# A change to a kernel

A Trainium2 kernel in raw Bass. Each change is traced through the code before it is run; then its result is given, and at the end why.

## The inputs

From the reference program:

~~~python
D_MODEL = 1024
BATCH = 1
SEQ = 256
DEPTH = 2
HEAD_DIM = 64
NSA_HEADS = 8
NSA_KV_HEADS = 2
NSA_GROUP = NSA_HEADS // NSA_KV_HEADS
MOBA_HEADS = 8
MIX_WIDTH = (NSA_HEADS + MOBA_HEADS) * HEAD_DIM
ROT_DIM = HEAD_DIM // 4
ROPE_THETA = 500000.0
CMP_LEN = 32
CMP_STRIDE = 16
CMP_HIDDEN = 256
SLC_BLOCK = 64
SLC_TOPN = 16
WINDOW = 512
MOBA_BLOCK = 256
MOBA_TOPK = 3
Q_BLOCK = 128
SLC_CHUNK = 128
MOBA_CHUNK = 32
D_FF = 2816
EPS = 1e-6
NEG = -1e30
FORCE_BONUS = 1e4
NSA_Q_COLS = NSA_HEADS * HEAD_DIM
NSA_KV_COLS = 3 * 2 * NSA_KV_HEADS * HEAD_DIM
NSA_GATE_COLS = NSA_HEADS * 3
MOBA_COLS = 3 * MOBA_HEADS * HEAD_DIM
IN_COLS = NSA_Q_COLS + NSA_KV_COLS + NSA_GATE_COLS + MOBA_COLS
A_HEADS = 8
IDX_HEADS = 4
IDX_DIM = 64
TOPK_MAX = 256
B_HEADS = 4
B_VDIM = 2 * HEAD_DIM
D_A = A_HEADS * HEAD_DIM
D_B = B_HEADS * B_VDIM
FFN_HIDDEN = -(-8 * D_MODEL // (3 * 256)) * 256
ROPE_THETA_2 = 10000.0
DENSE_Q_BLOCK = 128
SPARSE_Q_BLOCK = 32
POS_OFFSET_MAX = 4096
def setup_inputs(seed=0):
    out = dict(first_inputs(seed))
    for name, value in second_inputs(seed + 1).items():
        if name != "x":
            out[name + "_2"] = value
    return out
def setup_inputs(seed=0):
    import zlib
    import numpy as np
    out = dict(_drawn_inputs(seed))
    spreads = {}
    factors = {'pos_ck': 4.485,
     'norm_ffn2': 2.704,
     'a_q_norm_2': 8.0,
     'a_k_norm_2': 8.0,
     'idx_k_norm_2': 3.909,
     'b_q_norm_2': 6.398,
     'b_k_norm_2': 6.788,
     'b_subln_2': 3.718,
     'ffn_norm_2': 2.725}
    for name, (base, spread) in spreads.items():
        noise = np.random.default_rng([zlib.crc32(name.encode()), seed]).standard_normal(out[name].shape)
        drawn = base * np.exp(spread * noise) if base else spread * noise
        out[name] = __import__('jax').numpy.asarray(drawn.astype(out[name].dtype))
    for name, factor in factors.items():
        out[name] = (out[name] * factor).astype(out[name].dtype)
    return out
~~~

## The kernel

This version passes the check below. Parts that the changes do not touch are left out, as marked.

~~~python
import math
from contextlib import ExitStack
import concourse.bass as bass
from concourse import mybir
import numpy as np
ALU = mybir.AluOpType
ACT = mybir.ActivationFunctionType
AX = mybir.AxisListType
F32 = mybir.dt.float32
F32R = mybir.dt.float32r
I32 = mybir.dt.int32
P = 128
# ... lines 13 to 15 left out
KC = DM // P
# ... lines 17 to 24 left out
SLOTS = 4
UNIT = 2048
# ... lines 27 to 40 left out
P2_UP = P2_WIN + 2 * len(WIN2)
# ... lines 42 to 44 left out
GAIN_FFN1, GAIN_MIX, GAIN_FFN2, GAIN_ATTN, GAIN_FFN, GAIN_FINAL = (2 * KC * k for k in range(6))
# ... lines 46 to 68 left out
def build(nc, I, out):
    L = DEPTH
    with ExitStack() as ctx:
        def sb(name, shape, dt=F32):
            return ctx.enter_context(nc.sbuf_tensor(name, shape, dt))
        def sem(name):
            return ctx.enter_context(nc.semaphore(name))
        raw = sb("raw", [P, SLOTS, UNIT])
        w_hi = sb("w_hi", [P, SLOTS, UNIT], F32R)
        w_lo = sb("w_lo", [P, SLOTS, UNIT], F32R)
# ... lines 79 to 81 left out
        aT_hi, aT_lo = aT[:, 0], aT[:, 1]
# ... lines 83 to 110 left out
        ident = sb("ident", [P, P])
# ... lines 112 to 117 left out
        gain_cols = sb("gain_cols", [P, 88])
# ... lines 119 to 169 left out
        ps = ctx.enter_context(nc.psum_tensor("ps", [P, 8, 512], F32))
        loaded = [sem(f"loaded{s}") for s in range(SLOTS)]
        units_hi = sem("units_hi")
        units_split = sem("units_split")
        units_used = sem("units_used")
        rope_loaded = sem("rope_loaded")
        x_loaded = [sem(f"x_loaded{k}") for k in range(4)]
# ... lines 177 to 180 left out
        setup_loaded = sem("setup_loaded")
        final_gain_loaded = sem("final_gain_loaded")
        params1_loaded = sem("params1_loaded")
        params2_loaded = sem("params2_loaded")
        bias_loaded = sem("bias_loaded")
# ... lines 186 to 193 stand in the diff
        squares = sem("squares")
        mean_sq = sem("mean_sq")
        roots = sem("roots")
        rstd_ready = sem("rstd_ready")
        xn_ready = sem("xn_ready")
        stage_T = sem("stage_T")
        stage_hi = sem("stage_hi")
        stage_ready = sem("stage_ready")
# ... lines 202 to 307 left out
        ITEM2 = [8, 10, 0, 2, 4, 6, 11, 13, 15, 17]
        TBANK2 = [4, 5, 6, 7, 6, 7, 7, 7, 7, 7]
        NEGATED1, NEGATED2 = (6, 9, 10), (4, 5, 8, 9)
        PARTS = ((0, 0), (0, 1), (1, 0), (1, 1))
        FIRST_PARTS = ((0, 0), (1, 0), (0, 1), (1, 1))
# ... lines 313 to 318 stand in the diff
        UP_BANKS = ((4, 5), (0, 1), (6, 7), (2, 3))
        STAGE_BANKS_YB = (None, 6, None, 7)
        STAGE_BANKS_UP = (4, 6, 5, 7)
        HEAD_NORMS = ((0, 1792, 64, 2), (1, 1860, 32, 3), (2, 2372, 48, 4), (3, 0, 0, 0), (5, 512, 16, 1))
        relu = xn[:, :, 0:384]
# ... lines 324 to 332 left out
        def _(sp):
            def load(st, p, pieces, it=0):
                sp.wait_ge(units_split, st.freed(p, it))
                assert len(pieces) == 2
                for dst, src in pieces:
                    sp.dma_start(dst, src).then_inc(loaded[st.slot(p)], 16)
            def rows_of(w, l, r0, n, c0, m):
                return w[bass.ds(l, 1), r0:r0 + n * P, c0:c0 + m].rearrange("a (c p) m -> p (a c) m", p=P)
            def slot4(st, p):
                return raw[:, st.slot(p), :].rearrange("p (c n) -> p c n", c=4)
            def slot2(st, p):
                return raw[:, st.slot(p), :].rearrange("p (c n) -> p c n", c=2)
            def ffn_loads(st, l, p0, wg, up_off, wu, wd, first=False):
# ... lines 346 to 353 left out
                for t in range(1 if first else 0, 3):
                    tile(t, p0 + 2 * t)
                    if first and t == 1:
# ... lines 357 to 370 left out
            def ffn1_half(j, h, signal):
                for k, w in enumerate((I["w_ffn1_gate"], I["w_ffn1_up"])):
                    r0 = 512 * j + 256 * h
                    sp.dma_start(raw[:, j, :].rearrange("p (c n) -> p c n", c=4)[:, 2 * h:2 * h + 2, 256 * k:256 * k + 256],
                                 w[0:1, r0:r0 + 256, 0:256].rearrange("a (c p) m -> p (a c) m", p=P))\
                        .then_inc(signal, 16)
            def first_x(n):
                i, g = FIRST_PARTS[n]
                sp.dma_start(x[:, i, 512 * g:512 * g + 512], I["x"][0, P * i:P * i + P, 512 * g:512 * g + 512])\
                    .then_inc(x_loaded[n], 16)
            first_x(0)
            ffn1_half(0, 0, half_loaded[0])
            ffn1_half(0, 1, loaded[0])
# ... lines 384 to 387 left out
            ffn1_half(1, 1, loaded[1])
# ... lines 389 to 461 left out
        def _(pool):
# ... lines 463 to 525 left out
            for l in range(L):
                def rotate2(c0, n, tabs, scale=None):
# ... lines 528 to 533 left out
                    if scale is not None:
                        pool.wait_ge(head_sq, scale[1])
# ... lines 536 to 541 left out
                    if scale is not None:
                        pool.wait_ge(head_scale, scale[1])
# ... lines 544 to 582 left out
        def _(act):
            def split(st, p, it=0, m=None, c=4):
                s = st.slot(p)
                act.wait_ge(loaded[s], st.loads(p, it))
                act.wait_ge(units_used, st.freed(p, it))
                src, dst = raw[:, s, :], w_hi[:, s, :]
                if m is not None:
                    src, dst = (a.rearrange("p (c n) -> p c n", c=c)[:, :, 0:m] for a in (src, dst))
                nc.scalar.activation(dst, src, ACT.Copy).then_inc(units_hi, 1)
# ... lines 592 to 601 left out
            def turned_in(st, S, gain, X, p, banks=STAGE_BANKS):
                stage(S, gain, PARTS[:2], banks=banks)
                square(X, 0)
                split(st, p + 2)
                stage(S, gain, PARTS[2:], first=2, banks=banks)
# ... lines 607 to 609 left out
            def stage(S, gain=None, parts=PARTS, first=0, banks=STAGE_BANKS):
                for n, (i, g) in enumerate(parts, first):
                    act.wait_ge(stage_T, S + (n + 1))
                    bank = ps[:, banks[2 * i + g], :].rearrange("p (c t) -> p c t", c=4)
                    tok = slice(P * i, P * i + P)
                    if gain is None:
                        o = nc.scalar.activation(aT_hi[:, 4 * g:4 * g + 4, tok], bank, ACT.Copy)
                    else:
                        for c in range(4):
                            o = nc.scalar.activation(aT_hi[:, 4 * g + c, tok], bank[:, c], ACT.Copy,
                                                     scale=gain_cols[:, gain + 4 * g + c:gain + 4 * g + c + 1])
                    o.then_inc(stage_hi, 1)
            def ffn(st, F, N, p0, nxt, aside=None):
                def tile(t, pt, it=0):
# ... lines 624 to 629 left out
                    nc.scalar.activation(sil[:, b % 2], ps[:, bg:bg + 2, SEQ:2 * SEQ], ACT.Copy).then_inc(gate_lo, 1)
# ... lines 631 to 634 left out
                    nc.scalar.activation(gg[:, b % 2], ps[:, bu:bu + 2, SEQ:2 * SEQ], ACT.Copy).then_inc(up_lo, 1)
                def first_tile():
                    root(N)
                    act.wait_ge(units_used, st.used(p0 + 1))
                    for i in range(2):
                        o = nc.scalar.activation(sil[:, 0, i], ps[:, i, 0:256], ACT.Silu, scale=rstd[:, i:i + 1])
                    o.then_inc(silu_done, 1)
                def first_keep():
                    act.wait_ge(g_T, F + 1)
                    nc.scalar.activation(gT_hi[:, 0:2, :], ps[:, 5, :].rearrange("p (c n) -> p c n", c=2), ACT.Copy)\
                        .then_inc(gT_hi_done, 1)
                def keep(t, b):
# ... lines 647 to 650 left out
                    nc.scalar.activation(gT_hi[:, bass.ds(t * 2, 2), :], gg[:, b % 2], ACT.Copy).then_inc(gT_hi_done, 1)
# ... lines 652 to 660 left out
                nc.scalar.activation(ms[:, 0:1], ident[:, 0:1], ACT.Sqrt)
# ... lines 662 to 667 left out
            def tj(T, k, dst, bank, sign=1.0):
                act.wait_ge(tj_done, T + k + 1)
                nc.scalar.activation(dst, ps[:, bank, 0:dst.shape[1] * SEQ]
                                     .rearrange("p (c n) -> p c n", n=SEQ), ACT.Copy, scale=sign).then_inc(tj_act, 1)
            def rope():
                for n in range(2):
# ... lines 674 to 683 stand in the diff
            nc.scalar.activation(ms[:, 0:1], ident[:, 0:1], ACT.Copy)
            for l in range(L):
                st = stream1(l)
# ... lines 687 to 701 stand in the diff
                    split(st, 3)
                else:
                    turned_in(st, l * STAGES1, GAIN_FFN1 + l * KC, l * 3, P1_FFN1)
                ffn(st, l * 2, l * 3, P1_FFN1, [(st, P1_WIN), (st, P1_WIN + 1)], rope if l == 0 else None)
                act.wait_ge(gains_ready, 2)
                turned_in(st, l * STAGES1 + 4, GAIN_MIX + l * KC, l * 3 + 1, P1_WIN)
                T, J, O = l * TJ1, l * PAIRS1, l * 4
                def evac(n):
# ... lines 710 to 714 left out
                    nc.scalar.activation(dst, src, ACT.Copy, scale=rstd[:, 0:1]).then_inc(proj_act, 1)
                def item(k):
                    tj(T, k, tt1[:, ITEM1[k]:ITEM1[k] + 2, :], TBANK1[k], -1.0 if k in NEGATED1 else 1.0)
                def exps(k):
                    for e in range(2):
                        act.wait_ge(pair_masked, (J + k) * 4 + (2 * e + 2))
                        for i, (c, n) in enumerate(((0, P), (P, 2 * P))):
                            nc.scalar.activation(pair_p[:, k % 2, e, c:c + n], pair_p[:, k % 2, e, c:c + n], ACT.Exp,
                                                 bias=pair_max[:, k % 2, e, i:i + 1], scale=-1.0,
# ... lines 724 to 726 left out
                def probs_turned(k):
# ... lines 728 to 730 left out
                    nc.scalar.activation(pair_pT[k % 2][:, 0, :], ps[:, 6, 0:384], ACT.Copy).then_inc(pair_T_act, 1)
                def out_hi(n, bank, c0, m):
                    nc.scalar.activation(aT_hi[:, n:n + m // SEQ, :], ps[:, bank, c0:c0 + m]
                                         .rearrange("p (c t) -> p c t", t=SEQ), ACT.Copy).then_inc(outT_hi, 1)
# ... lines 735 to 743 left out
                for k, dst in enumerate((kflat, vflat)):
                    o = nc.scalar.activation(dst[:, 0:960].rearrange("p (c n) -> p c n", n=60)[:, :, 0:30],
                                             att[:, 992 + 480 * k:992 + 480 * k + 480]
                                             .rearrange("p (c n) -> p c n", n=30), ACT.Copy)
# ... lines 748 to 776 left out
                nc.scalar.activation(h1, ps[0:60, 1, :].rearrange("p (k n) -> p k n", k=2), ACT.Copy)\
# ... lines 778 to 790 left out
                nc.scalar.activation(flat_cex, flat_csc, ACT.Exp, scale=DH ** -0.5).then_inc(c_exp, 1)
# ... lines 792 to 797 left out
                nc.scalar.activation(pcT[:, 0:P], ps[:, 6, 384:512], ACT.Copy).then_inc(cT_ready_act, 1)
# ... lines 799 to 821 left out
            for l in range(L):
                st = stream2(l)
                B = l * STAGES2 + STAGES1 * L
# ... lines 825 to 851 left out
                def evac_half(n, i):
# ... lines 853 to 857 left out
                    nc.scalar.activation(proj2[:, i, c0:c0 + m], ps[:, BANK2[n][i], 0:m], ACT.Copy,
                                         scale=rstd[:, i:i + 1]).then_inc(tile_done if i else proj_act, 1)
# ... lines 860 to 896 left out
                def probs_turned(k):
# ... lines 898 to 900 left out
                    nc.scalar.activation(pair_pT[k % 2][:, 0, :], ps[:, 6, 0:384], ACT.Copy).then_inc(pair_T_act, 1)
# ... lines 902 to 906 left out
                def sparse_hi(h):
                    act.wait_ge(pair_out, J + (2 * h + 6))
                    nc.scalar.activation(ya_hi[:, 2 * h:2 * h + 2, :],
                                         ps[:, 2 + h, :].rearrange("p (c t) -> p c t", t=SEQ), ACT.Copy)\
                        .then_inc(outT_hi, 1)
                def diff_hi():
                    for i in range(2):
                        act.wait_ge(stage_T, B + (5 + i))
                        nc.scalar.activation(yb_hi[:, :, P * i:P * i + P],
                                             ps[:, 6 + i, :].rearrange("p (c t) -> p c t", c=4), ACT.Copy)\
                            .then_inc(stage_hi, 1)
# ... lines 918 to 926 left out
                if l == 0:
                    for i in range(2):
                        nc.scalar.activation(x[:, i, :], xn[:, i, :], ACT.Copy, scale=rstd[:, 2 + i:3 + i])\
# ... lines 930 to 988 left out
                probs_turned(5)
                act.wait_ge(yb_ms, l + 1)
                nc.scalar.activation(ms[:, 0:8], ms[:, 0:8], ACT.Sqrt).then_inc(yb_root, 1)
                exps(6)
                sparse_hi(0)
# ... lines 994 to 1001 stand in the diff
                gate(GATES2 + DM)
                split(st, P2_UP + 3)
                sparse_hi(1)
                act.wait_ge(tile_done, W + 11)
                gate(GATES2)
                split(st, P2_OUT)
                stage(B + 6, parts=((0, 0), (1, 0)), banks=STAGE_BANKS_UP)
                split(st, P2_OUT + 1)
                split(st, P2_OUT + 2)
                stage(B + 6, parts=((0, 1), (1, 1)), first=2, banks=STAGE_BANKS_UP)
# ... lines 1012 to 1018 left out
        def _(dve):
            V = nc.vector
            def split(st, p, it=0, m=None, c=4):
                s = st.slot(p)
                dve.wait_ge(units_hi, st.index(p, it) + 1)
                a, h, o = raw[:, s, :], w_hi[:, s, :].bitcast(F32), w_lo[:, s, :]
                if m is not None:
                    a, h, o = (v.rearrange("p (c n) -> p c n", c=c)[:, :, 0:m] for v in (a, h, o))
                V.tensor_tensor(o, a, h, ALU.subtract).then_inc(units_split, 1)
# ... lines 1028 to 1042 left out
            def stage(S, gain=None, parts=PARTS, first=0, banks=STAGE_BANKS):
                for n, (i, g) in enumerate(parts, first):
                    dve.wait_ge(stage_hi, S + (n + 1))
                    bank = ps[:, banks[2 * i + g], :].rearrange("p (c t) -> p c t", c=4)
                    tok = slice(P * i, P * i + P)
                    hi = aT_hi[:, 4 * g:4 * g + 4, tok].bitcast(F32)
                    if gain is None:
                        o = V.tensor_tensor(aT_lo[:, 4 * g:4 * g + 4, tok], bank, hi, ALU.subtract)
                    else:
                        for c in range(4):
                            o = V.scalar_tensor_tensor(aT_lo[:, 4 * g + c, tok], bank[:, c],
                                                       gain_cols[:, gain + 4 * g + c:gain + 4 * g + c + 1], hi[:, c],
                                                       ALU.mult, ALU.subtract)
                    o.then_inc(stage_ready, 1)
            def residual(st, R, p_last, scale, S=None, gain=None, src=((0, 1), (2, 3)), banks=STAGE_BANKS,
                         final=False, last=False):
                for i in range(2):
# ... lines 1060 to 1063 left out
                    for n in range(2):
# ... lines 1065 to 1071 left out
                        o = V.scalar_tensor_tensor(xs, ps[:, src[i][n], :],
                                                   sum_scale[:, i:i + 1] if scale is None else scale,
# ... lines 1074 to 1079 left out
                    if i == 0 and S is not None:
                        stage(S, gain, PARTS[:2], banks=banks)
            def turned_in(st, S, gain, p, banks=STAGE_BANKS):
                split(st, p + 2)
                stage(S, gain, PARTS[2:], first=2, banks=banks)
                split(st, p + 3)
            def ffn(st, F, R, N, p0, nxt, scale=0.5, S=None, gain=None, final=False, aside=None, last=False):
# ... lines 1087 to 1106 left out
                def first_tile():
                    norm(N)
                    for i in range(2):
                        o = V.tensor_scalar(rstd_diag[:, P * i:P * i + P], ident[:, :], rstd[:, i:i + 1], None, ALU.mult)
                    o.then_inc(diag_ready, 1)
                    V.tensor_scalar(sum_scale[:, :], rstd[:, 0:2], scale, None, ALU.mult)
# ... lines 1113 to 1117 left out
                def keep(t, b):
# ... lines 1119 to 1123 left out
                    V.tensor_tensor(gT_lo[:, bass.ds(t * 2, 2), :], g, gT_hi[:, bass.ds(t * 2, 2), :].bitcast(F32),
                                    ALU.subtract).then_inc(gT_ready, 1)
# ... lines 1126 to 1143 left out
            dve.sem_inc(units_split, SLOTS)
# ... lines 1145 to 1150 left out
            def rope():
# ... lines 1152 to 1159 left out
                for n, (turn, shift) in enumerate(((0.25, math.pi / 2), (0.0, 0.0))):
# ... lines 1161 to 1165 left out
                    V.tensor_scalar(turns, turns, MAGIC, None, ALU.subtract)
# ... lines 1167 to 1176 left out
            def other_gains():
                dve.wait_ge(consts_ready, 1)
                V.tensor_tensor(fold[:, :], ident[0:60, 0:30], ident[0:60, 30:60], ALU.add).then_inc(fold_ready, 1)
                dve.wait_ge(setup_loaded, 16 * 7)
                dve.wait_ge(gains_T, 2)
                V.tensor_copy(gain_cols[:, 2 * KC:88], ps[:, 6, 0:88 - 2 * KC])
                V.drain()
                V.tensor_tensor(gain_cols[:, GAIN_ATTN:GAIN_ATTN + KC], gain_cols[:, GAIN_ATTN:GAIN_ATTN + KC],
# ... lines 1185 to 1195 stand in the diff
            for l in range(L):
# ... lines 1197 to 1217 stand in the diff
                ffn(st, l * 2, l * 3, l * 3, P1_FFN1, [(st, P1_WIN), (st, P1_WIN + 1)],
                    S=l * STAGES1 + 4, gain=GAIN_MIX + l * KC, aside=other_gains if l == 0 else None)
                turned_in(st, l * STAGES1 + 4, GAIN_MIX + l * KC, P1_WIN)
                for t in (kflat, vflat):
                    V.memset(t[:, 960:1028].bitcast(F32), 0.0)
# ... lines 1223 to 1232 left out
                def flatten(k):
                    dve.wait_ge(tj_done, T + k + 1)
                    src = ps[:, TBANK1[k], :].rearrange("p (g t) -> p g t", g=2)
                    for g in range(2):
                        for j in range(2):
                            q = slice(DH * j, DH * j + DH)
# ... lines 1239 to 1245 left out
                def masked(k):
                    dve.wait_ge(pair_scores, J + (k + 1))
                    if k >= 2:
                        dve.wait_ge(pair_T, (J + k) * 2 - 2)
                    dve.sem_inc(wait_over, 1)
                    for e in range(2):
                        for i, (c, n) in enumerate(((0, P), (P, 2 * P))):
                            V.tensor_tensor_reduce(out=pair_p[:, k % 2, e, c:c + n], in0=ps[:, 4 + e, c:c + n],
                                                   in1=causal[:, c:c + n], scale=DH ** -0.5, scalar=3.0e38,
                                                   op0=ALU.add, op1=ALU.min, accum_out=pair_max[:, k % 2, e, i:i + 1])\
                                .then_inc(pair_masked, 1)
                def probs(k):
                    dve.wait_ge(pair_exp, (J + k) * 2 + 2)
                    V.reciprocal(factor[:, 2 * (k % 2):2 * (k % 2) + 2, :], sums[:, 2 * (k % 2):2 * (k % 2) + 2, :])
                    V.drain()
                    gates = pair1(k)[3]
                    if k < SCALED1:
                        f = pair_factor[:, k % 2, :, :]
                        assert gates[1] - gates[0] == 12
                        V.tensor_tensor(f, f, gates1[:, :, gates[0]:gates[0] + 13:12].rearrange("p i e -> p e i"), ALU.mult)\
                            .then_inc(pair_factors, 1)
                        return
                    for e in range(2):
                        for i, (c, n) in enumerate(((0, P), (P, 2 * P))):
                            q = pair_p[:, k % 2, e, c:c + n]
                            f = pair_factor[:, k % 2, e, i:i + 1]
                            if gates is None:
                                o = V.tensor_scalar(q, q, f, None, ALU.mult)
                            else:
                                o = V.tensor_scalar(q, q, f, gates1[:, i, gates[e]:gates[e] + 1], ALU.mult, ALU.mult)
                    o.then_inc(pair_probs, 1)
# ... lines 1277 to 1281 left out
                def out_lo(part, n, bank, c0, m):
                    dve.wait_ge(outT_hi, O + (part + 1))
                    V.tensor_tensor(aT_lo[:, n:n + m // SEQ, :], ps[:, bank, c0:c0 + m]
                                    .rearrange("p (c t) -> p c t", t=SEQ),
                                    aT_hi[:, n:n + m // SEQ, :].bitcast(F32), ALU.subtract).then_inc(outT_ready, 1)
# ... lines 1287 to 1315 left out
                masked(0)
                split(st, P1_CK + 1)
                probs(0)
                evac(3)
                masked(1)
                split(st, P1_CK + 2)
                probs(1)
                probs_turned(0)
                masked(2)
                split(st, P1_CK + 3)
                probs(2)
                probs_turned(1)
                masked(3)
                split(st, win1_unit(4))
                probs(3)
                probs_turned(2)
                masked(4)
                split(st, win1_unit(4) + 1)
                probs(4)
                probs_turned(3)
                masked(5)
                split(st, win1_unit(5))
                probs_turned(4)
                probs(5)
# ... lines 1340 to 1344 left out
                masked(6)
# ... lines 1346 to 1353 left out
                probs(6)
# ... lines 1355 to 1362 left out
                V.tensor_tensor(flat_csc, flat_csc, lanes(cmp_max[:, :], 16), ALU.subtract).then_inc(cs_shifted, 1)
# ... lines 1364 to 1380 left out
                masked(7)
                probs_turned(6)
                split(st, P1_OUT)
                probs(7)
                item(7)
                dve.wait_ge(c_T, l + 1)
                V.tensor_copy(pcT[:, P:2 * P], ps[:, 7, 384:512]).then_inc(cT_ready_dve, 1)
                item(9)
# ... lines 1389 to 1402 stand in the diff
                split(st, P1_OUT + 2)
                probs_turned(10)
                probs(11)
                moba_lo(0)
                probs_turned(11)
# ... lines 1408 to 1415 left out
                ffn(st, l * 2 + 1, l * 3 + 2, l * 3 + 2, P1_FFN2, [(after, 0, 0, m), (after, 1, 0, m)],
                    S=(l + 1) * STAGES1, gain=GAIN_FFN1 + (l + 1) * KC if l + 1 < L else GAIN_ATTN,
                    final=l + 1 == L)
            for l in range(L):
                st = stream2(l)
                B = l * STAGES2 + STAGES1 * L
                N = l * 2 + 6
                if l == 0:
                    stage(B, GAIN_ATTN, PARTS[2:], first=2)
# ... lines 1425 to 1427 left out
                else:
                    stage(B, GAIN_ATTN + l * KC, PARTS[2:], first=2)
# ... lines 1430 to 1469 left out
                def index_score(h):
                    dve.wait_ge(idx_relu, l * 4 + h + 1)
                    for i, (c, n) in enumerate(((0, P), (P, 2 * P))):
                        V.scalar_tensor_tensor(score[:, c:c + n], relu[:, h % 2, c:c + n], iw[:, i, h:h + 1],
                                               (causal if h == 0 else score)[:, c:c + n], ALU.mult,
                                               ALU.subtract if h == 0 else ALU.add)
# ... lines 1476 to 1485 left out
                def masked(k):
                    dve.wait_ge(pair_scores, J + (k + 1))
                    if k >= 2:
                        dve.wait_ge(pair_T, (J + k) * 2 - 2)
                    dve.sem_inc(wait_over, 1)
                    for e in range(2):
                        for i, (c, n) in enumerate(((0, P), (P, 2 * P))):
                            V.tensor_tensor_reduce(out=pair_p[:, k % 2, e, c:c + n], in0=ps[:, 4 + e, c:c + n],
                                                   in1=(causal if k < 4 else score)[:, c:c + n], scale=DH ** -0.5,
                                                   scalar=3.0e38, op0=ALU.add, op1=ALU.min,
                                                   accum_out=pair_max[:, k % 2, e, i:i + 1]).then_inc(pair_masked, 1)
                def probs(k):
                    dve.wait_ge(pair_exp, (J + k) * 2 + 2)
                    V.reciprocal(factor[:, 2 * (k % 2):2 * (k % 2) + 2, :], sums[:, 2 * (k % 2):2 * (k % 2) + 2, :])
                    V.drain()
                    for i, (c, n) in enumerate(((0, P), (P, 2 * P))):
                        p0, p1 = (pair_p[:, k % 2, e, c:c + n] for e in range(2))
                        f0, f1 = (pair_factor[:, k % 2, e, i:i + 1] for e in range(2))
                        if k < 4:
                            V.tensor_scalar(p1, p1, f1, lam[:, 2:3], ALU.mult, ALU.mult)
                        else:
                            V.tensor_scalar(p1, p1, f1, None, ALU.mult)
                            o = V.tensor_scalar(p0, p0, f0, None, ALU.mult)
                    if k < 4:
                        V.drain()
                        for i, (c, n) in enumerate(((0, P), (P, 2 * P))):
                            p0, p1 = (pair_p[:, k % 2, e, c:c + n] for e in range(2))
                            o = V.scalar_tensor_tensor(p0, p0, pair_factor[:, k % 2, 0, i:i + 1], p1, ALU.mult, ALU.add)
                    o.then_inc(pair_probs, 1)
# ... lines 1515 to 1519 left out
                def sparse_lo(h):
                    dve.wait_ge(outT_hi, O + (h + 1))
                    V.tensor_tensor(ya_lo[:, 2 * h:2 * h + 2, :], ps[:, 2 + h, :].rearrange("p (c t) -> p c t", t=SEQ),
                                    ya_hi[:, 2 * h:2 * h + 2, :].bitcast(F32), ALU.subtract).then_inc(outT_ready, 1)
                def diff_lo():
                    for i in range(2):
                        dve.wait_ge(stage_hi, B + (5 + i))
                        V.tensor_tensor(yb_lo[:, :, P * i:P * i + P], ps[:, 6 + i, :].rearrange("p (c t) -> p c t", c=4),
                                        yb_hi[:, :, P * i:P * i + P].bitcast(F32), ALU.subtract).then_inc(stage_ready, 1)
# ... lines 1529 to 1532 left out
                def up_b(n):
                    dve.wait_ge(units_used, st.used(P2_UP + 2 * n))
# ... lines 1535 to 1537 left out
                def up_a(n, i):
# ... lines 1539 to 1541 left out
                    else:
                        dve.wait_ge(units_used, st.used(P2_UP + 2 * n + 1))
# ... lines 1544 to 1574 left out
                masked(0)
                head_scales(3)
                dve.wait_ge(lam_exp, l + 1)
                V.tensor_tensor(lam[:, 2:3], lam[:, 1:2], lam[:, 0:1], ALU.subtract)
                V.drain()
                V.tensor_tensor(lam[:, 2:3], lam[:, 2:3], par2[:, 704:705], ALU.subtract)
                V.drain()
                probs(0)
                win_split(6, 0)
                masked(1)
                win_split(6, 1)
                probs(1)
                best(1)
                split(st, P2_WIN + 14)
                masked(2)
                head_sums(4)
                item(7)
                probs(2)
# ... lines 1593 to 1595 left out
                masked(3)
                best(2)
                probs(3)
# ... lines 1599 to 1608 left out
                masked(4)
                split(st, P2_WIN + 17)
                probs(4)
# ... lines 1612 to 1616 left out
                masked(5)
                gate(8, 0)
                probs(5)
# ... lines 1620 to 1627 left out
                masked(6)
# ... lines 1629 to 1631 left out
                probs(6)
                gate(9, 0)
                split(st, P2_UP)
                sparse_lo(0)
                gate(9, 1)
# ... lines 1637 to 1645 stand in the diff
                sparse_lo(1)
                split(st, P2_UP + 3)
                up_b(0)
                split(st, P2_OUT)
                up_a(0, 0)
                up_a(0, 1)
                stage(B + 6, parts=((0, 0), (1, 0)), banks=STAGE_BANKS_UP)
# ... lines 1653 to 1656 left out
                stage(B + 6, parts=((0, 1), (1, 1)), first=2, banks=STAGE_BANKS_UP)
# ... lines 1658 to 1667 left out
                ffn(st, l + 4, l * 2 + 7, l * 2 + 7, P2_FFN, [] if last else [(after, 0, 0, m), (after, 1, 0, m)],
                    scale=1.0, S=None if last else B + STAGES2, gain=None if last else GAIN_ATTN + (l + 1) * KC,
                    last=last)
        @block.tensor
        def _(pe):
# ... lines 1673 to 1677 left out
            def split_ready(st, p, it=0):
                pe.wait_ge(units_split, st.index(p, it) + (1 + SLOTS))
            def turned(src, i, g, banks=STAGE_BANKS):
                for c in range(4):
                    o = nc.tensor.transpose(ps[:, banks[2 * i + g], P * c:P * c + P],
                                            src[:, i, P * (4 * g + c):P * (4 * g + c) + P], ident[:, :])
                o.then_inc(stage_T, 1)
            def stage(src, ready, n, i, banks=STAGE_BANKS):
                pe.wait_ge(ready, n * 2 + (i + 1))
                turned(src, i, 0, banks)
                turned(src, i, 1, banks)
            def second_half(src, ready, n, banks=STAGE_BANKS):
                return lambda j, k: stage(src, ready, n, 1, banks) if (j, k) == (0, 2) else None
            def full_k(st, S, pt, it, banks, m, beside=None, before=None, half=None):
                for j, i in ((0, 0), (0, 1), (1, 0), (1, 1)) if S is None else ((0, 0), (1, 0), (0, 1), (1, 1)):
# ... lines 1693 to 1697 left out
                    if S is not None:
                        pe.wait_ge(stage_ready, S + (1 + 2 * i + j))
                    for c in range(4):
                        k = 4 * j + c
                        o = three(ps[:, banks[i], 0:m], aT_hi[:, k, P * i:P * i + P], aT_lo[:, k, P * i:P * i + P],
                                  w_hi[:, st.slot(p), 512 * c:512 * c + m], w_lo[:, st.slot(p), 512 * c:512 * c + m],
# ... lines 1704 to 1709 left out
                            beside(j, 4 * i + c)
            def first_turned(n):
                pe.wait_ge(x_loaded[n], 16)
                turned(x, *FIRST_PARTS[n])
            def first_tile(st):
# ... lines 1715 to 1723 stand in the diff
                                  w_hi[:, st.slot(j), 512 * c:512 * c + 512], w_lo[:, st.slot(j), 512 * c:512 * c + 512],
                                  k == 0, k == KC - 1)
                        if i == 1 and c == 3:
                            o.then_inc(units_used, 1)
                        if (n, c) == (0, 0):
                            first_turned(1)
                        elif (n, c) == (0, 3):
                            first_turned(2)
                        elif (n, c) == (1, 3):
                            first_turned(3)
            def wide(st, p, u, src_hi, src_lo, k0, order=(0, 1), between=None, late=None):
                split_ready(st, p)
                for i in order:
                    if between is not None and i == order[1]:
                        between()
                    for n in range(2):
                        for c in range(2):
# ... lines 1741 to 1744 left out
                            o = three(ps[:, 2 * i + n, :], src_hi[:, k, P * i:P * i + P],
                                      src_lo[:, k, P * i:P * i + P], w_hi[:, st.slot(p), w:w + 512],
                                      w_lo[:, st.slot(p), w:w + 512], u == 0 and c == 0, False)
                o.then_inc(units_used, 1)
            def wide_pair(st, p, src_hi, src_lo, k0, ready, late):
                for i in range(2):
                    for d in range(2):
# ... lines 1752 to 1754 left out
                        for n in range(2):
                            for c in range(2):
# ... lines 1757 to 1760 left out
                                o = three(ps[:, 2 * i + n, :], src_hi[:, k, P * i:P * i + P],
                                          src_lo[:, k, P * i:P * i + P], w_hi[:, st.slot(p + d), w:w + 512],
                                          w_lo[:, st.slot(p + d), w:w + 512], False, d == 1 and c == 1)
# ... lines 1764 to 1769 left out
            def ffn(st, F, S, p0, X, nxt=None, banks=STAGE_BANKS, aside=None):
                def turned_tile(t, pt, it=0):
                    b = pt // 2 - p0 // 2
                    for j in range(2):
# ... lines 1774 to 1777 left out
                        for n in range(4):
# ... lines 1779 to 1782 left out
                            for c in range(4):
                                k, w = 4 * j + c, 512 * c + P * n
                                wh, wl = w_hi[:, st.slot(p), w:w + P], w_lo[:, st.slot(p), w:w + P]
                                M(o, wh, aT[:, :, k, :], start=k == 0, stop=False, skip_group_check=True)
                                r = M(o[:, 0], wl, aT_hi[:, k, :], start=False, stop=k == KC - 1, skip_group_check=True)
# ... lines 1788 to 1799 left out
                for c in range(2):
                    for i in range(2):
                        o = nc.tensor.transpose(ps[:, 5, SEQ * c + P * i:SEQ * c + P * i + P],
                                                gg[:, 0, i, P * c:P * c + P], ident[:, :])
# ... lines 1804 to 1815 left out
                wide_pair(st, p0 + U_UP + U_DOWN - 2, gT_hi, gT_lo, 2 * (U_DOWN - 2),
                          lambda i, d: pe.wait_ge(gT_ready, F * FT + (U_DOWN - 1 + d)) if i == 0 else None,
                          (lambda: stage(x, x_ready, nxt, 0)) if nxt is not None else None)
            def tjobs(T, ks, jobs, src, tbank=lambda k: 4 + k % 4):
                for k in ks:
                    for e, c0 in enumerate(jobs[k]):
                        for i in range(2):
# ... lines 1823 to 1828 left out
                            o = nc.tensor.transpose(ps[:, tbank(k), SEQ * e + P * i:SEQ * e + P * i + P],
                                                    block_in, ident[:, :])
                    o.then_inc(tj_done, 1)
            pe.sem_inc(units_used, SLOTS)
            def busy(n):
                for _ in range(n):
                    nc.tensor.transpose(ps[:, 3, 0:P], ident[:, :], ident[:, :])
            pe.wait_ge(ident_ready, 1)
# ... lines 1837 to 1844 stand in the diff
                    pe.wait_ge(setup_loaded, 16 * 7)
                    nc.tensor.transpose(ps[:, 6, 0:88 - 2 * KC], gain_rows[:, :], ident[0:88 - 2 * KC, 0:88 - 2 * KC])\
                        .then_inc(gains_T, 1)
                ffn(st, l * 2, l * STAGES1, P1_FFN1, l * 3, l * 3 + 1, aside=other_gains if l == 0 else None)
                T, J, O, W = l * TJ1, l * PAIRS1, l * 4, l * 6
# ... lines 1850 to 1854 left out
                def pair_qk(k):
# ... lines 1856 to 1858 left out
                    for i, (c, n) in enumerate(((0, P), (P, 2 * P))):
                        for e in range(2):
                            q = slice(DH * e, DH * e + DH)
# ... lines 1862 to 1864 left out
                def pair_turn(k):
# ... lines 1866 to 1872 left out
                    for e in range(2):
                        for n in range(3):
                            o = nc.tensor.transpose(ps[:, 6 + e, P * n:P * n + P],
                                                    pair_p[:, k % 2, e, P * n:P * n + P], ident[:, :])
                        o.then_inc(pair_T, 1)
                def pair_pv(k):
# ... lines 1879 to 1881 left out
                    first = k in (0, 4, 8, 10)
                    for t, (c, n) in enumerate(((0, 2 * P), (2 * P, P))):
                        for e in range(2):
                            o = M(ps[DH * e:DH * e + DH, bank, c0 + 2 * P - n:c0 + 2 * P],
                                  proj1[:, t, v0[e]:v0[e] + DH], pair_pT[k % 2][:, e, c:c + n],
                                  start=first and t == 0, stop=t == 1 and k >= 8, skip_group_check=True)
# ... lines 1888 to 1891 left out
                def beside_kv(j, k):
                    if (j, k) == (0, 2):
                        stage(x, x_ready, l * 3 + 1, 1)
                        pe.wait_ge(params1_loaded, (l + 1) * 80)
                        pe.sem_inc(wait_over, 1)
                        nc.tensor.transpose(ps[:, 3, 0:32], pos_rows[:, :], ident[0:32, 0:32]).then_inc(pos_T, 1)
# ... lines 1898 to 2096 left out
            for l in range(L):
                st = stream2(l)
                T, W, A, D = l * TJ2 + TJ1 * L, l * 11, l * 5 + 10, l * 5 + 12
                B, J, O = l * STAGES2 + STAGES1 * L, l * PAIRS2 + PAIRS1 * L, l * 2 + 4 * L
# ... lines 2101 to 2140 left out
                def pair_turn(k):
# ... lines 2142 to 2146 left out
                    if k == 7:
                        pe.wait_ge(stage_ready, B + 6)
# ... lines 2149 to 2272 left out
                first = second_half(x, x_ready, 6 if l == 0 else l * 2 + 7)
# ... lines 2274 to 2292 left out
                def diff_ready(i, c):
                    if c == 0:
                        pe.wait_ge(stage_ready, B + (5 + i))
# ... lines 2296 to 2319 left out
                def second():
                    pe.wait_ge(xn_ready, l * 4 + 3)
                    turned(xn, 0, 1, STAGE_BANKS_UP)
                    pe.wait_ge(stage_ready, B + 8)
# ... lines 2324 to 2326 left out
                pe.wait_ge(stage_ready, B + 7)
# ... lines 2328 to 2330 left out
                wide_pair(st, P2_OUT + U_OUT - 2, aT_hi, aT_lo, 2 * (U_OUT - 2),
                          lambda i, d: pe.wait_ge(stage_ready, B + (9 + i)),
# ... lines 2333 to 2362 left out
~~~

## The check

Each version is built for the chip and then run in the instruction-level simulator with its race detector on. The run must end, and the outputs must be finite and agree with the reference within bounds. A version can fail by a data race, a semaphore race, a deadlock, NaN or inf, wrong values, a read of memory that it has not written, or a refusal by the build. The simulator fills memory that was never written with NaN and refuses most reads of bytes that still belong to an earlier tile.

## Change 1, to the kernel above

~~~diff
--- before.py
+++ after.py
@@ -186,8 +186,10 @@
         x_stored = sem("x_stored")
         consts_ready = sem("consts_ready")
         gains_T = sem("gains_T")
+        first_hi = sem("first_hi")
+        quarter_hi = sem("quarter_hi")
+        quarter_split = sem("quarter_split")
         half_hi = sem("half_hi")
-        half_split = sem("half_split")
         gains_ready = sem("gains_ready")
         x_ready = sem("x_ready")
         final_scaled = sem("final_scaled")
@@ -313,6 +315,7 @@
         BANK1 = ((0, 1), (2, 3), (0, 1), (2, 3), (0, 1), (0, 1))
         STAGE_BANKS = (4, 5, 6, 7)
         STAGE_BANKS_FFN2 = (5, 6, 7, 2)
+        FIRST_BANKS = (4, 2)
         TILE_BANKS = ((0, 4), (2, 6))
         OUT_BANKS1 = ((0, 3), (1, 4))
         BANK2 = ((0, 1), (2, 3), (0, 1), (2, 3), (0, 1), (3, 0), (1, 3), (0, 1), (3, 0), (1, 3), (0, 1))
@@ -674,10 +677,23 @@
                     act.wait_ge(rope_arg, n + 1)
                     nc.scalar.activation(cs2[:, n, :, :], rope_tmp[:, 64 * n:64 * n + 64].rearrange("p (i f) -> p i f", i=2),
                                          ACT.Sin).then_inc(rope_sin, 1)
-            def first_half(j, h):
+            def first_stage():
+                act.wait_ge(stage_T, 1)
+                for c in range(4):
+                    o = nc.scalar.activation(aT_hi[:, c, 0:P], ps[:, FIRST_BANKS[c // 2], P * c:P * c + P], ACT.Copy,
+                                             scale=gain_cols[:, GAIN_FFN1 + c:GAIN_FFN1 + c + 1])
+                    if c % 2 == 1:
+                        o.then_inc(stage_hi if c == 3 else first_hi, 1)
+            def first_quarters(j, h):
                 act.wait_ge(loaded[j] if h else half_loaded[j], 32)
-                part = slice(1024 * h, 1024 * h + 1024)
-                nc.scalar.activation(w_hi[:, j, part], raw[:, j, part], ACT.Copy).then_inc(units_hi if h else half_hi, 1)
+                for c in (2 * h, 2 * h + 1):
+                    part = slice(512 * c, 512 * c + 512)
+                    nc.scalar.activation(w_hi[:, j, part], raw[:, j, part], ACT.Copy)\
+                        .then_inc(units_hi if c == 3 else quarter_hi, 1)
+            def third_unit():
+                act.wait_ge(loaded[2], 32)
+                nc.scalar.activation(w_hi[:, 2, 0:1024], raw[:, 2, 0:1024], ACT.Copy).then_inc(half_hi, 1)
+                nc.scalar.activation(w_hi[:, 2, 1024:2048], raw[:, 2, 1024:2048], ACT.Copy).then_inc(units_hi, 1)
             act.dma_start(first_rows[:, :], I["norm_ffn1"].rearrange("l (c p) -> (l c) p", p=P))\
                 .then_inc(first_gains_loaded, 16)
             act.wait_ge(ident_ready, 1)
@@ -687,15 +703,15 @@
                 after = stream1(l + 1) if l + 1 < L else stream2(0)
                 if l == 0:
                     act.wait_ge(gains_ready, 1)
-                    stage(0, GAIN_FFN1, FIRST_PARTS[:1])
-                    first_half(0, 0)
-                    first_half(0, 1)
+                    first_stage()
+                    first_quarters(0, 0)
+                    first_quarters(0, 1)
                     stage(0, GAIN_FFN1, FIRST_PARTS[1:2], first=1)
-                    first_half(1, 0)
                     stage(0, GAIN_FFN1, FIRST_PARTS[2:3], first=2)
-                    first_half(1, 1)
-                    stage(0, GAIN_FFN1, FIRST_PARTS[3:], first=3)
-                    split(st, 2)
+                    first_quarters(1, 0)
+                    first_quarters(1, 1)
+                    stage(0, GAIN_FFN1, FIRST_PARTS[3:4], first=3)
+                    third_unit()
                     square(0, 0)
                     square(0, 1)
                     squared()
@@ -994,8 +1010,8 @@
                 split(st, P2_UP)
                 probs_turned(6)
                 exps(7)
+                diff_hi()
                 split(st, P2_UP + 1)
-                diff_hi()
                 split(st, P2_UP + 2)
                 probs_turned(7)
                 act.wait_ge(tile_done, W + 9)
@@ -1185,11 +1201,31 @@
                                 gain_cols[:, GAIN_FINAL:GAIN_FINAL + KC], ALU.mult).then_inc(gains_ready, 1)
                 V.drain()
                 rope()
-            def first_half(j, h):
-                dve.wait_ge(units_hi if h else half_hi, j + 1)
-                part = slice(1024 * h, 1024 * h + 1024)
-                V.tensor_tensor(w_lo[:, j, part], raw[:, j, part], w_hi[:, j, part].bitcast(F32), ALU.subtract)\
-                    .then_inc(units_split if h else half_split, 1)
+            def first_stage():
+                for c in range(4):
+                    if c == 0:
+                        dve.wait_ge(first_hi, 1)
+                    if c == 2:
+                        dve.wait_ge(stage_hi, 1)
+                    o = V.scalar_tensor_tensor(aT_lo[:, c, 0:P], ps[:, FIRST_BANKS[c // 2], P * c:P * c + P],
+                                               gain_cols[:, GAIN_FFN1 + c:GAIN_FFN1 + c + 1],
+                                               aT_hi[:, c, 0:P].bitcast(F32), ALU.mult, ALU.subtract)
+                o.then_inc(stage_ready, 1)
+            def first_quarters(j, h):
+                for c in (2 * h, 2 * h + 1):
+                    if c == 3:
+                        dve.wait_ge(units_hi, j + 1)
+                    else:
+                        dve.wait_ge(quarter_hi, 3 * j + c + 1)
+                    part = slice(512 * c, 512 * c + 512)
+                    V.tensor_tensor(w_lo[:, j, part], raw[:, j, part], w_hi[:, j, part].bitcast(F32), ALU.subtract)\
+                        .then_inc(units_split if c == 3 else quarter_split, 1)
+            def third_unit():
+                dve.wait_ge(half_hi, 1)
+                V.tensor_tensor(w_lo[:, 2, 0:1024], raw[:, 2, 0:1024], w_hi[:, 2, 0:1024].bitcast(F32), ALU.subtract)
+                dve.wait_ge(units_hi, 3)
+                V.tensor_tensor(w_lo[:, 2, 1024:2048], raw[:, 2, 1024:2048], w_hi[:, 2, 1024:2048].bitcast(F32),
+                                ALU.subtract).then_inc(units_split, 1)
             dve.wait_ge(gains_T, 1)
             V.tensor_copy(gain_cols[:, 0:2 * KC], ps[:, 0, 0:2 * KC]).then_inc(gains_ready, 1)
             V.drain()
@@ -1197,21 +1233,21 @@
                 st = stream1(l)
                 after = stream1(l + 1) if l + 1 < L else stream2(0)
                 if l == 0:
-                    stage(0, GAIN_FFN1, FIRST_PARTS[:1])
-                    first_half(0, 0)
-                    first_half(0, 1)
+                    first_stage()
+                    first_quarters(0, 0)
+                    first_quarters(0, 1)
                     stage(0, GAIN_FFN1, FIRST_PARTS[1:2], first=1)
-                    first_half(1, 0)
+                    stage(0, GAIN_FFN1, FIRST_PARTS[2:3], first=2)
+                    first_quarters(1, 0)
+                    first_quarters(1, 1)
                     dve.wait_ge(x_loaded[0], 16)
                     dve.wait_ge(x_loaded[2], 16)
                     dve.sem_inc(x_ready, 1)
-                    stage(0, GAIN_FFN1, FIRST_PARTS[2:3], first=2)
-                    first_half(1, 1)
+                    stage(0, GAIN_FFN1, FIRST_PARTS[3:4], first=3)
                     dve.wait_ge(x_loaded[1], 16)
                     dve.wait_ge(x_loaded[3], 16)
                     dve.sem_inc(x_ready, 1)
-                    stage(0, GAIN_FFN1, FIRST_PARTS[3:], first=3)
-                    split(st, 2)
+                    third_unit()
                     split(st, 3)
                 else:
                     turned_in(st, l * STAGES1, GAIN_FFN1 + l * KC, P1_FFN1)
@@ -1389,14 +1425,14 @@
                 probs_turned(7)
                 masked(8)
                 split(st, P1_OUT + 1)
-                probs(8)
                 out_lo(0, 0, 2, 0, 512)
                 out_lo(1, 2, 3, 0, 512)
+                probs(8)
+                masked(9)
                 evac(5)
-                masked(9)
                 probs_turned(8)
+                probs(9)
                 masked(10)
-                probs(9)
                 probs_turned(9)
                 probs(10)
                 masked(11)
@@ -1637,9 +1673,9 @@
                 probs_turned(6)
                 masked(7)
                 probs(7)
-                split(st, P2_UP + 1)
                 diff_lo()
                 gate(10, 0)
+                split(st, P2_UP + 1)
                 split(st, P2_UP + 2)
                 probs_turned(7)
                 gate(10, 1)
@@ -1715,9 +1751,9 @@
                 for n, (i, j) in enumerate(FIRST_PARTS):
                     pe.wait_ge(stage_ready, n + 1)
                     for c in range(4):
-                        if i == 0 and c == 0:
-                            pe.wait_ge(half_split, j + 1)
-                        if i == 0 and c == 2:
+                        if i == 0 and c < 3:
+                            pe.wait_ge(quarter_split, 3 * j + c + 1)
+                        if i == 0 and c == 3:
                             split_ready(st, j)
                         k = 4 * j + c
                         o = three(ps[:, i, :], aT_hi[:, k, P * i:P * i + P], aT_lo[:, k, P * i:P * i + P],
@@ -1837,8 +1873,11 @@
             busy(8)
             pe.wait_ge(first_gains_loaded, 16)
             nc.tensor.transpose(ps[:, 0, 0:2 * KC], first_rows[:, :], ident[0:2 * KC, 0:2 * KC]).then_inc(gains_T, 1)
-            first_turned(0)
-            busy(24)
+            pe.wait_ge(x_loaded[0], 16)
+            for c in range(4):
+                o = nc.tensor.transpose(ps[:, FIRST_BANKS[c // 2], P * c:P * c + P], x[:, 0, P * c:P * c + P], ident[:, :])
+            o.then_inc(stage_T, 1)
+            busy(22)
             for l in range(L):
                 st = stream1(l)
                 def other_gains():
~~~

### Trace

1. The hunks, in order.
- Semaphores: adds `first_hi`, `quarter_hi`, `quarter_split`; removes `half_split`.
- Adds `FIRST_BANKS = (4, 2)`.
- ScalarE: new `first_stage` (banks 4 and 2, `aT_hi`, `first_hi`, `stage_hi`), `first_quarters` (`w_hi` slots 0 and 1), `third_unit` (slot 2, `half_hi`).
- ScalarE, l = 0: new call order; `third_unit` replaces `split(st, 2)`.
- ScalarE, second stream: `diff_hi()` moves before `split(st, P2_UP + 1)`.
- VectorE: matching `first_stage`, `first_quarters`, `third_unit` (`aT_lo`, `w_lo`).
- VectorE, l = 0: new call order.
- VectorE, first stream: `probs(8)` moves after both `out_lo`, `masked(9)` before `evac(5)`, `probs(9)` before `masked(10)`.
- VectorE, second stream: `split(st, P2_UP + 1)` moves after `diff_lo()` and `gate(10, 0)`.
- TensorE `first_tile`: per-quarter waits.
- TensorE start: four transposes into banks 4 and 2; `busy(24)` becomes `busy(22)`.

2. First transposes. c = 0, 1 write bank 4, columns 0:128 and 128:256. c = 2, 3 write bank 2, columns 256:384 and 384:512. Only the last increments `stage_T`. The Trainium skill, page "TensorE: Matmul & The Clock Gate", states that matmuls complete in program order, so `stage_T >= 1` covers all four. The readers use the same index `ps[:, FIRST_BANKS[c // 2], P * c:P * c + P]`, so every column read was written. `pe.wait_ge(x_loaded[0], 16)` keeps the wait that `first_turned(0)` had. `busy` writes bank 3 only.

3. Can ScalarE and VectorE meet in one bank in `first_stage`? The Trainium skill, page "PSUM — Partial Sum Buffer", counts two readers on one bank as a collision. ScalarE reads bank 4 at c = 0, 1 and raises `first_hi` on c = 1, then reads bank 2 and raises `stage_hi` to 1 on c = 3. VectorE starts on bank 4 after `first_hi >= 1`, while ScalarE is on bank 2. VectorE reaches bank 2 after `stage_hi >= 1`. The signal for c = 0 and c = 2 rides on the next activation of the same strict FIFO queue, a later instruction on separate columns. The banks stay apart. `gain_cols[:, 0:16]` is written by VectorE, drained, and awaited on ScalarE by `gains_ready >= 1`. Each VectorE instruction takes one PSUM tensor input.

4. Who writes banks 2 and 4 next? `first_turned(1..3)` use FIRST_PARTS (1,0), (0,1), (1,1), giving banks 6, 5, 7. `first_tile` accumulates into banks 0 and 1. All later TensorE work follows `pe.wait_ge(stage_ready, 1)`, raised on VectorE's last read of bank 2, which itself follows ScalarE's last read. The earlier user of bank 2 does not exist in the printed start-up. Both banks are free when reused.

5. Quarter counts. ScalarE raises `quarter_hi` to 1, 2, 3 for j = 0, c = 0, 1, 2, then `units_hi` to 1. For j = 1 it raises `quarter_hi` to 4, 5, 6, then `units_hi` to 2. VectorE waits `3 * j + c + 1`: 1, 2, 3, then 4, 5, 6, and `units_hi >= j + 1`. `quarter_split` runs the same way and TensorE waits the same values. At c = 3 `split_ready(st, j)` waits `units_split >= j + 5`; the start value is 4, and the increments give 5 and 6. For i = 1 the trips n = 1 and n = 3 follow n = 0 and n = 2, which already waited for all four quarters of that slot. Loads: `ffn1_half(j, h)` fills c = 2h, 2h + 1 with two DMAs, each +16, and ScalarE waits for 32. Each of these semaphores has one incrementing engine after set-up, and the values match.

6. `third_unit`. `loaded[2] >= 32` equals the first `load` of two pieces into slot 2; the body of the first load in `ffn_loads` is left out. The removed `split(st, 2)` also waited on `units_used >= st.freed(2)`. Unit 2 is the first use of slot 2, so no earlier reader of `w_hi[:, 2]` or `w_lo[:, 2]` exists. `half_hi` is now raised only here, to 1, and VectorE waits for 1. `units_hi` reaches 3 on the second half, and `units_split` reaches 7 on VectorE's second half. The first VectorE half carries no increment and is covered by the later one on the same FIFO queue; the two write disjoint columns. `split(st, 3)` then expects `units_hi >= 4` and gives `units_split` 8, as its index requires.

7. Does the new start order form a cycle? ScalarE stage 2 waits `stage_T >= 2`, from `first_turned(1)` after (0,0), which needs `stage_ready >= 1` and `quarter_split >= 1`; both come earlier. ScalarE stage 3 waits `stage_T >= 3`, from `first_turned(2)` after (0,3), which needs `units_split >= 5`, from `first_quarters(0, 1)`. ScalarE stage 4 waits `stage_T >= 4`, after (1,3), which needs `stage_ready >= 2`. TensorE n = 2 needs `stage_ready >= 3` and `quarter_split` 4 to 6, none of which waits on TensorE past n = 0. n = 3 needs `stage_ready >= 4`, given after `first_quarters(1, 1)`. The chain ends. Stage banks 6, 5, 7 are each read by VectorE after ScalarE's `stage_hi`. The `x_ready` increments keep their `x_loaded` waits.

8. First stream reorder. `masked(9)` waits `pair_T >= 2 * (J + 9) - 2`, the transposes of pair 7, before it rewrites `pair_p[:, 1]`. It still follows `probs(8)`. `masked(10)` waits for the transposes of pair 8 and now comes later. `probs(9)` waits on `pair_exp` for pair 9, which needs `masked(9)` only from VectorE, and it uses parity 1 of `factor`. Two questions arise. Does `out_lo`, now ahead of `probs(8)`, wait on an `out_hi` that needs `pair_probs` of pair 8? `first = k in (0, 4, 8, 10)` shows a new group starting at pair 8, so parts 0 and 1 plausibly close at pair 7; the places of `out_hi` on ScalarE and of `pair_qk(9)` on TensorE are left out. Does `masked(9)` ahead of `evac(5)` wait on scores that need `evac(5)`? The body of `evac` is left out. Printed lines show no cycle.

9. Second stream reorder. `diff_hi` waits `stage_T >= B + 5, B + 6` and reads banks 6 and 7. Bank 6 was read by ScalarE in `probs_turned(6)` earlier, and VectorE's `probs_turned(6)` precedes `diff_lo`. ScalarE's `split(st, P2_UP + 1)` now follows `diff_hi`, and VectorE's follows `diff_lo` and `gate(10, 0)`, so both engines agree on the order. The `stage_hi`, `stage_ready`, `units_hi` and `units_split` increments keep their order within each semaphore. A hang would need TensorE to wait for unit `P2_UP + 1` before the `yb` transposes or before tile 10; those lines are left out. `pair_turn(7)` waits `stage_ready >= B + 6`, which ties the transposes to pair 7. Delaying the ScalarE split adds order before its `w_hi` write, and it keeps its `units_used` wait.

10. Weighing. The start-up rewrite closes on printed lines: counts match, no cycle forms, no unwritten bytes are read, and space is unchanged. The reorders of steps 8 and 9 show no fault in what is printed, with a deadlock as the remaining risk in omitted TensorE lines. The riskiest new access is VectorE's read of bank 2 beside ScalarE's, closed by `dve.wait_ge(stage_hi, 1)` at c = 2. The forecast is a pass.

Verdict before the run: it passes the check (chance of passing: 72 in 100).

### Result

The version passed the check. It also gave the right result on a Trainium2 chip.

## Why change 1 passed

A near version failed with a data race:

~~~text
PsumBankConflict: PSUM bank conflict (core 0): DVE READ(ps) and the earlier Activation READ(ps) both use PSUM bank 4, partitions 0-31, and nothing orders them: the earlier instruction is Activation instruction #6 and engine DVE is only synchronized with Activation instructions through #3.
Prior Instruction I-1526 : ACT Activation out=[dt.float32r@aT_set+768:[[4096, 128], [1, 128]]] in=[dt.float32@ps_set+2432:[[4096, 128], [1, 128]], 0, dt.float32@gain_cols_set+3:[[88, 128], [1, 1]], 0] func=ActivationFunctionType.Copy  update:S[stage_hi]++1
[cut]
~~~

From that version to this one (the hunks that bear on the fault; 3 others are left out):

~~~diff
--- before.py
+++ after.py
@@ -316,4 +316,5 @@
         STAGE_BANKS = (4, 5, 6, 7)
         STAGE_BANKS_FFN2 = (5, 6, 7, 2)
+        FIRST_BANKS = (4, 2)
         TILE_BANKS = ((0, 4), (2, 6))
         OUT_BANKS1 = ((0, 3), (1, 4))
@@ -677,12 +678,11 @@
                     nc.scalar.activation(cs2[:, n, :, :], rope_tmp[:, 64 * n:64 * n + 64].rearrange("p (i f) -> p i f", i=2),
                                          ACT.Sin).then_inc(rope_sin, 1)
-            def first_stage(n):
-                act.wait_ge(stage_T, n + 1)
-                i, g = FIRST_PARTS[n]
+            def first_stage():
+                act.wait_ge(stage_T, 1)
                 for c in range(4):
-                    nc.scalar.activation(aT_hi[:, 4 * g + c, P * i:P * i + P],
-                                         ps[:, STAGE_BANKS[2 * i + g], P * c:P * c + P], ACT.Copy,
-                                         scale=gain_cols[:, GAIN_FFN1 + 4 * g + c:GAIN_FFN1 + 4 * g + c + 1])\
-                        .then_inc(stage_hi if c == 3 else first_hi, 1)
+                    o = nc.scalar.activation(aT_hi[:, c, 0:P], ps[:, FIRST_BANKS[c // 2], P * c:P * c + P], ACT.Copy,
+                                             scale=gain_cols[:, GAIN_FFN1 + c:GAIN_FFN1 + c + 1])
+                    if c % 2 == 1:
+                        o.then_inc(stage_hi if c == 3 else first_hi, 1)
             def first_quarters(j, h):
                 act.wait_ge(loaded[j] if h else half_loaded[j], 32)
@@ -1202,15 +1202,13 @@
                 V.drain()
                 rope()
-            def first_stage(n):
-                i, g = FIRST_PARTS[n]
+            def first_stage():
                 for c in range(4):
-                    if c == 3:
-                        dve.wait_ge(stage_hi, n + 1)
-                    else:
-                        dve.wait_ge(first_hi, 3 * n + c + 1)
-                    o = V.scalar_tensor_tensor(aT_lo[:, 4 * g + c, P * i:P * i + P],
-                                               ps[:, STAGE_BANKS[2 * i + g], P * c:P * c + P],
-                                               gain_cols[:, GAIN_FFN1 + 4 * g + c:GAIN_FFN1 + 4 * g + c + 1],
-                                               aT_hi[:, 4 * g + c, P * i:P * i + P].bitcast(F32), ALU.mult, ALU.subtract)
+                    if c == 0:
+                        dve.wait_ge(first_hi, 1)
+                    if c == 2:
+                        dve.wait_ge(stage_hi, 1)
+                    o = V.scalar_tensor_tensor(aT_lo[:, c, 0:P], ps[:, FIRST_BANKS[c // 2], P * c:P * c + P],
+                                               gain_cols[:, GAIN_FFN1 + c:GAIN_FFN1 + c + 1],
+                                               aT_hi[:, c, 0:P].bitcast(F32), ALU.mult, ALU.subtract)
                 o.then_inc(stage_ready, 1)
             def first_quarters(j, h):
@@ -1876,5 +1874,8 @@
             pe.wait_ge(first_gains_loaded, 16)
             nc.tensor.transpose(ps[:, 0, 0:2 * KC], first_rows[:, :], ident[0:2 * KC, 0:2 * KC]).then_inc(gains_T, 1)
-            first_turned(0)
+            pe.wait_ge(x_loaded[0], 16)
+            for c in range(4):
+                o = nc.tensor.transpose(ps[:, FIRST_BANKS[c // 2], P * c:P * c + P], x[:, 0, P * c:P * c + P], ident[:, :])
+            o.then_inc(stage_T, 1)
             busy(22)
             for l in range(L):
~~~

The rule comes from the Trainium skill, page "PSUM — Partial Sum Buffer". Two engines on one bank × quadrant collide, read against read included, even on disjoint columns. The message applies the same rule.

In the near version all four blocks of the first part lay in `STAGE_BANKS[2 * i + g]`, bank 4, and ScalarE signalled after each block. I-1526 reads `ps_set+2432` = 4 × 512 + 384 with `gain_cols_set+3` and raises `stage_hi`, so it is c = 3. If #6 is c = 3, then #3 is c = 0. The VectorE instruction is not printed. It is likely its c = 0 read, released by `dve.wait_ge(first_hi, 3 * n + c + 1)` = 1, while nothing orders it after ScalarE's other three reads of bank 4.

This version splits the blocks with `FIRST_BANKS[c // 2]` in the transposes and in both readers, and signals only `if c % 2 == 1`. `dve.wait_ge(first_hi, 1)` therefore follows ScalarE's last read of bank 4, and `dve.wait_ge(stage_hi, 1)` follows its last read of bank 2. The overlap that remains is VectorE on bank 4 beside ScalarE on bank 2.

The generic `stage` keeps four blocks in one bank and is safe, because `o.then_inc(stage_hi, 1)` comes only after all four. The near version on a chip: not run.

The trace in hindsight. Step 3 decided it: it tested read against read per bank and closed both banks with the right waits. Step 10 ranked bank 2 as riskiest; the near version broke on bank 4, which step 3 had also closed.

Step 4 is false in "All later TensorE work follows `pe.wait_ge(stage_ready, 1)`": `busy(22)` comes before that wait. It writes bank 3 only, so the conclusion stands.

Steps 5 and 6 rested on the left-out `st.index` and first load of slot 2. Steps 8 and 9 rested on left-out ScalarE and TensorE order, and "plausibly close at pair 7" was a guess. The run ended, which settles their deadlock doubts.

To carry over. When a ScalarE-to-VectorE handoff out of PSUM is cut into finer signals, check that each signal follows the first engine's last read of that whole bank, not only of those columns. Pieces meant to overlap must lie in different banks (or quadrants).
